# A change to a kernel

A Trainium2 kernel in Tile. Each change is traced through the code before it is run; then its result is given, and at the end why.

## The inputs

From the reference program:

~~~python
D_MODEL = 1024
BATCH = 1
SEQ = 1024
DEPTH = 2
GRID_W = 64
CTX_LEN = 256
N_FOURIER_GROUPS = 4
FOURIER_GROUP_DIM = D_MODEL // 8
FOURIER_WIDTH = N_FOURIER_GROUPS * FOURIER_GROUP_DIM
N_SGU_HEADS = 4
SGU_HEAD_DIM = D_MODEL // 8
SGU_WIDTH = N_SGU_HEADS * SGU_HEAD_DIM
CHUNK = 128
EVEN_IN_WIDTH = FOURIER_WIDTH + 2 * SGU_WIDTH
EVEN_OUT_WIDTH = FOURIER_WIDTH + SGU_WIDTH
NA_HEADS = 16
NA_HEAD_DIM = D_MODEL // NA_HEADS
WIN_H = 8
WIN_W = 16
D_FF = 2816
CONV_W = 3
N_MOD = 6
EPS = 1e-6
NEG_INF = -1e30
N_EVEN = (DEPTH + 1) // 2
N_ODD = DEPTH // 2
kernel_name = "hybrid_fourier_sgu_natten_dit"
_drawn_inputs = setup_inputs
def setup_inputs(seed: int = 0) -> dict:
    key = jax.random.key(seed)
    ks = jax.random.split(key, 24)
    nrm = jax.random.normal
    D = D_MODEL
    return {
        "x": nrm(ks[0], (BATCH, SEQ, D), jnp.float32),
        "c": nrm(ks[1], (BATCH, D), jnp.float32),
        "ctx": nrm(ks[2], (BATCH, CTX_LEN, D), jnp.float32),
        "c_ctx": nrm(ks[3], (D,), jnp.float32),
        "norm1_g": 1.0 + 0.1 * nrm(ks[4], (DEPTH, D), jnp.float32),
        "norm2_g": 1.0 + 0.1 * nrm(ks[5], (DEPTH, D), jnp.float32),
        "ada_w": 0.5 * D ** -0.5 * nrm(ks[6], (DEPTH, D, N_MOD * D), jnp.float32),
        "ada_b": 0.02 * nrm(ks[7], (DEPTH, N_MOD * D), jnp.float32),
        "even_w_in": D ** -0.5 * nrm(ks[8], (N_EVEN, D, EVEN_IN_WIDTH), jnp.float32),
        "even_w_s": CHUNK ** -0.5 * nrm(ks[9], (N_EVEN, N_SGU_HEADS, CHUNK, CHUNK), jnp.float32),
        "even_b_s": 1.0 + 0.1 * nrm(ks[10], (N_EVEN, N_SGU_HEADS, CHUNK), jnp.float32),
        "even_w_out": EVEN_OUT_WIDTH ** -0.5 * nrm(ks[11], (N_EVEN, EVEN_OUT_WIDTH, D), jnp.float32),
        "odd_w_qkv": D ** -0.5 * nrm(ks[12], (N_ODD, D, 3 * D), jnp.float32),
        "odd_q_g": 1.0 + 0.1 * nrm(ks[13], (N_ODD, NA_HEAD_DIM), jnp.float32),
        "odd_k_g": 1.0 + 0.1 * nrm(ks[14], (N_ODD, NA_HEAD_DIM), jnp.float32),
        "odd_rpb": 0.1 * nrm(ks[15], (N_ODD, NA_HEADS, 2 * WIN_H - 1, 2 * WIN_W - 1), jnp.float32),
        "odd_w_o": D ** -0.5 * nrm(ks[16], (N_ODD, D, D), jnp.float32),
        "ffn_w_up": D ** -0.5 * nrm(ks[17], (DEPTH, D, 2 * D_FF), jnp.float32),
        "ffn_conv_w": CONV_W ** -0.5 * nrm(ks[18], (DEPTH, CONV_W, D_FF), jnp.float32),
        "ffn_conv_b": 0.02 * nrm(ks[19], (DEPTH, D_FF), jnp.float32),
        "ffn_w_down": D_FF ** -0.5 * nrm(ks[20], (DEPTH, D_FF, D), jnp.float32),
    }
def setup_inputs(seed=0):
    import zlib
    import numpy as np
    out = dict(_drawn_inputs(seed))
    spreads = {}
    factors = {'ctx': 2.769,
     'even_b_s': 3.456,
     'odd_q_g': 8.0,
     'odd_k_g': 8.0,
     'odd_rpb': 29.066,
     'ffn_conv_b': 8.0}
    for name, (base, spread) in spreads.items():
        noise = np.random.default_rng([zlib.crc32(name.encode()), seed]).standard_normal(out[name].shape)
        drawn = base * np.exp(spread * noise) if base else spread * noise
        out[name] = __import__('jax').numpy.asarray(drawn.astype(out[name].dtype))
    for name, factor in factors.items():
        out[name] = (out[name] * factor).astype(out[name].dtype)
    return out
~~~

## The kernel

This version passes the check below. Parts that the changes do not touch are left out, as marked.

~~~python
import math
from contextlib import ExitStack
import concourse.bass as bass
import concourse.tile as tile
from concourse import mybir
from concourse.masks import make_identity
from concourse._compat import with_exitstack
F32 = mybir.dt.float32
F32R = mybir.dt.float32r
AF = mybir.ActivationFunctionType
ALU = mybir.AluOpType
PSUM = bass.MemoryType.PSUM
P = 128
D = 1024
KD = D // P
NL = 1024
NCX = 256
NMOD = 6
DFF = 2816
NF = DFF // P
HEADS = 16
HD = 64
NPAIR = HEADS // 2
EPS = 1e-6
GRID_W = 64
ROWS = 16
CB = 8
SPAR = 1
PASSES = ((0, 0), (0, 1), (1, 0))
def f32(ap):
    return ap.bitcast(F32)
class Net:
    def __init__(self, ctx, tc, a):
        self.ctx, self.tc, self.nc, self.a = ctx, tc, tc.nc, a
        self.uid = 0
    def nm(self, s):
        self.uid += 1
        return f"{s}_{self.uid}"
    def t(self, pool, shape, tag, dtype=F32, bufs=None):
        if bufs is None:
            bufs = self.psbufs.get(tag)
        kw = {} if bufs is None else {"bufs": bufs}
        return pool.tile(shape, dtype, tag=tag, name=self.nm(tag), **kw)
    def split(self, h, l, src):
        self.nc.scalar.activation(h, src, AF.Copy)
        self.nc.vector.tensor_tensor(l, src, f32(h), ALU.subtract)
    def weights(self, src):
        nc = self.nc
        raw = self.t(self.wpool, [P, KD, P], "wr", bufs=2)
        nc.sync.dma_start(raw, src.rearrange("(k p) n -> p k n", p=P))
        w = self.t(self.wpool, [P, 2, KD, P], "wh", F32R, bufs=2)
        self.split(w[:, 0], w[:, 1], raw)
        return lambda part, k: w[:, part, k, :]
    def ffn_weights(self, layer, pool, bufs):
        res = []
        for lo in (0, DFF):
            raw = self.t(self.wpool, [P, KD, P], "wr", bufs=2)
            self.nc.sync.dma_start(raw, self.a["ffn_w_up"][layer][:, lo:lo + P].rearrange("(k p) n -> p k n", p=P))
            ts = []
            for i in range(2):
                ts.append(self.t(pool, [P, 2, 4, P], "wd", F32R, bufs=bufs))
                self.split(ts[i][:, 0], ts[i][:, 1], raw[:, 4 * i:4 * i + 4])
            res.append(lambda part, k, ts=ts: ts[k // 4][:, part, k % 4, :])
        return res
    def proj(self, items, srcs, order=range(KD), by_block=False, hooks=None):
        nc = self.nc
        order = list(order)
        hooks = hooks or {}
        if by_block:
            for i, s in enumerate(srcs):
                some = [(w, outs[i:i + 1]) for w, outs in items if len(outs) > i]
                self.proj(some, [s], order, hooks=hooks if i == 0 else None)
            return
        for ki, k in enumerate(order):
            for w, outs in items:
                for pi, (wp, sp) in enumerate(PASSES):
                    for s, o in zip(srcs, outs):
                        nc.tensor.matmul(o, w(wp, k), s(k, sp),
                                         start=(ki == 0 and pi == 0),
                                         stop=(ki == len(order) - 1 and pi == 2))
            if ki in hooks:
                hooks[ki]()
    def mm3(self, out, l, r, first=True, last=True):
        nc = self.nc
        for i, (a, b) in enumerate(PASSES):
            nc.tensor.matmul(out, l[a], r[b], start=(first and i == 0), stop=(last and i == 2))
    def rows(self, sp):
        nc, a = self.nc, self.a
        cp = self.cpool
        self.ident = self.t(cp, [P, P], "ident")
        make_identity(nc, self.ident)
        self.sT = self.t(cp, [P, KD, 32], "sT")
        nc.gpsimd.memset(self.sT, 0.0)
        r1 = self.t(sp, [P, P], "r1")
        rows = [("c", a["c"].rearrange("b (k p) -> (b k) p", p=P)),
                ("cc", a["c_ctx"].rearrange("(k p) -> k p", p=P)),
                ("n1", a["norm1_g"].rearrange("l (k p) -> (l k) p", p=P)),
                ("n2", a["norm2_g"].rearrange("l (k p) -> (l k) p", p=P)),
                ("cb", a["ffn_conv_b"].rearrange("l (k p) -> (l k) p", p=P))]
        self.at = at = {}
        n = 0
        for i, (key, ap) in enumerate(rows):
            at[key] = n
            (nc.sync if i % 2 == 0 else nc.scalar).dma_start(r1[n:n + ap.shape[0], :], ap)
            n += ap.shape[0]
        r2 = self.t(sp, [P, P], "r2")
        nc.scalar.dma_start(r2[0:96, :], a["ada_b"].rearrange("l (k p) -> (l k) p", p=P))
        self.rws = [(r1, n), (r2, 96)]
    def setup(self, sp):
        nc, tc, a = self.nc, self.tc, self.a
        cp = self.cpool
        self.ones = self.t(cp, [P, P], "ones")
        nc.gpsimd.memset(self.ones, 1.0 / D)
        blk = self.t(sp, [P, P], "blkf")
        nc.gpsimd.memset(blk, 0.0)
        nc.gpsimd.memset(blk[0:HD, 0:HD], 1.0 / HD)
        nc.gpsimd.memset(blk[HD:P, HD:P], 1.0 / HD)
        self.blk = self.t(cp, [P, P], "blk", F32R)
        nc.vector.tensor_copy(self.blk, blk)
        self.eps = self.t(cp, [P, 1], "eps")
        nc.gpsimd.memset(self.eps, EPS)
        at = self.at
        r3 = self.t(sp, [P, P], "r3")
        nc.scalar.dma_start(r3[0:66, :], a["ffn_conv_w"][0].rearrange("w (k p) -> (w k) p", p=P))
        for i, g in enumerate(("odd_q_g", "odd_k_g")):
            nc.scalar.dma_start(r3[66 + i:67 + i, 0:HD], a[g])
            nc.scalar.dma_start(r3[66 + i:67 + i, HD:P], a[g])
        r4 = self.t(sp, [P, P], "r4")
        nc.scalar.dma_start(r4[0:66, :], a["ffn_conv_w"][1].rearrange("w (k p) -> (w k) p", p=P))
        self.rws += [(r3, 68), (r4, 66)]
        cols = []
        for r, m in self.rws:
            pt = self.t(self.ps, [P, 512], "pq")
            nc.tensor.transpose(pt[:, :m], r[:m, :], self.ident[:m, :m])
            c = self.t(cp, [P, m], f"cols{len(cols)}")
            nc.vector.tensor_copy(c, pt[:, :m])
            cols.append(c)
            if len(cols) == 1:
                nc.scalar.activation(self.sT[:, :, 0], c[:, 0:8], AF.Silu)
                nc.scalar.activation(self.sT[:, :, 1], c[:, 8:16], AF.Silu)
        k1, self.adab, c3, c4 = cols
        self.n1g = k1[:, at["n1"]:at["n1"] + 16]
        self.n2g = k1[:, at["n2"]:at["n2"] + 16]
        self.convb = k1[:, at["cb"]:at["cb"] + 44]
        self.convw = (c3[:, 0:66], c4[:, 0:66])
        self.kg = c3[:, 67:68]
        self.qg = self.t(cp, [P, 1], "qg")
        nc.vector.tensor_scalar(self.qg, c3[:, 66:67], -(HD ** -0.5), None, ALU.mult)
        self.mod = self.t(cp, [P, 2, 2, NMOD, KD], "mod")
        self.gs = self.t(cp, [P, 2, 2, 2, KD], "gs")
    def ada(self, layer, j, pool):
        nc, a = self.nc, self.a
        acc = self.t(self.ps, [P, 512], "pq")
        for k in range(KD):
            w = self.t(pool, [P, D], "adaw", bufs=3)
            nc.sync.dma_start(w, a["ada_w"][layer, k * P:(k + 1) * P, j * D:(j + 1) * D])
            for q in range(4):
                nc.tensor.matmul(acc[32 * q:32 * q + 32, 0:256], self.sT[:, k, :], w[:, 256 * q:256 * q + 256],
                                 start=(k == 0), stop=(k == KD - 1), tile_position=(0, 32 * q))
            yield
        m = self.t(self.cpool, [P, 256], "adam")
        nc.vector.tensor_copy(m, acc[:, 0:256])
        tr = self.t(self.ps, [P, 512], "pq")
        for b in range(2):
            nc.tensor.transpose(tr[:, b * P:(b + 1) * P], m[:, b * P:(b + 1) * P], self.ident)
        trv = tr[:, 0:256].rearrange("p (b q s) -> p s q b", b=2, q=4)
        bias = self.adab[:, layer * 48 + j * 8:layer * 48 + j * 8 + 8].rearrange("p (q b) -> p q b", b=2)
        for s in range(2):
            nc.vector.tensor_tensor(self.mod[:, layer, s, j, :].rearrange("p (q b) -> p q b", b=2),
                                    trv[:, s], bias, ALU.add)
        if j in (1, 4):
            n = 0 if j == 1 else 1
            g = (self.n1g if n == 0 else self.n2g)[:, layer * 8:layer * 8 + 8]
            for s in range(2):
                nc.vector.scalar_tensor_tensor(self.gs[:, layer, n, s, :], self.mod[:, layer, s, j, :], 1.0, g,
                                               ALU.add, ALU.mult)
        yield
    def spread(self, col, n):
        nc = self.nc
        pm = self.t(self.ps, [P, 512], "pq")
        for i in range(n):
            nc.tensor.matmul(pm[:, i * P:(i + 1) * P], col[:, i:i + 1].broadcast_to([P, P]), self.ident,
                             start=True, stop=True)
        return pm[:, :n * P]
    def colsum(self, x):
        n = x.shape[1] // P
        pm = self.t(self.ps, [P, 512], "pq")
        for i in range(n):
            self.nc.tensor.matmul(pm[:, i:i + 1], x[:, i * P:(i + 1) * P], self.ones[:, 0:1], start=True, stop=True)
        return pm[:, :n]
    def sq_add(self, k, acc, x, tmp):
        nc = self.nc
        nc.scalar.activation(acc if k == 0 else tmp, x, AF.Square)
        if 0 < k < KD - 1:
            nc.gpsimd.tensor_tensor(acc, acc, tmp, ALU.add)
    def presum(self, acc):
        pre = self.t(self.cpool, [P, 4], "pre", bufs=3)[:, :acc.shape[1] // P]
        self.nc.vector.tensor_copy(pre, self.colsum(acc))
        return pre
    def rstd_col(self, pre, last):
        nc = self.nc
        n = last.shape[1] // P
        col = self.t(self.cpool, [P, 4], "rcol", bufs=3)[:, :n]
        nc.vector.tensor_tensor(col, self.colsum(last), pre, ALU.add)
        nc.scalar.activation(col, col, AF.Sqrt, bias=self.eps)
        nc.vector.reciprocal(col, col)
        return col
    def rstd(self, pre, last, out):
        n = last.shape[1] // P
        self.nc.scalar.activation(out, self.spread(self.rstd_col(pre, last), n), AF.Copy)
    def finish(self, mats, srcs, blks, order, update, acc, tmps, norm):
        hooks = {}
        for i, ((c, st, xs, hs), src) in enumerate(zip(blks, srcs)):
            for e, w, outs in mats:
                self.proj([(w, [outs[i]])], [src], order, hooks=hooks)
                hooks = {}
                with self.tc.high_priority():
                    update(e, i, outs[i])
                    self.sq_add(e, acc[:, c], xs[e], tmps[e % 2][:, c])
            col = []
            def sums(c=c, col=col):
                with self.tc.high_priority():
                    col.append(self.rstd_col(self.presum(acc[:, c]), tmps[1][:, c]))
            def rest(i=i, c=c, col=col):
                with self.tc.high_priority():
                    self.nc.scalar.activation(acc[:, c], self.spread(col[0], col[0].shape[1]), AF.Copy)
                norm(i)
            hooks = {2: sums, 5: rest}
        return hooks
    def warm_sqrt(self):
        self.nc.scalar.activation(self.t(self.cpool, [P, 1], "warm"), self.eps, AF.Sqrt)
    def norm_block(self, xs, r, hs, layer, n, s, scratch):
# ... lines 233 to 236 left out
        ts = {}
        def scaled(k):
            ts[k] = scratch()[:, :w]
            nc.vector.scalar_tensor_tensor(ts[k], xs[k], gs[:, k:k + 1], r, ALU.mult, ALU.mult)
# ... lines 241 to 248 left out
    def norm_tiles(self, pool, T, bufs):
        a, b, c = (self.t(pool, [P, 2 * T], "act", F32R, bufs=bufs) for _ in range(3))
        ring = [c[:, i * 512:(i + 1) * 512] for i in range(2 * T // 512)]
        n = [0]
        def scratch():
            n[0] += 1
            return f32(ring[n[0] % len(ring)])
        return f32(a[:, 0:T]), (f32(a[:, T:]), f32(b[:, 0:T])), scratch
    def blocks(self, xl, xc, hl, hc):
        res = []
        for lo in (0, 512):
            c = slice(lo, lo + 512)
            res.append((c, 0, [x[:, c] for x in xl], hl and [[p[:, c] for p in h] for h in hl]))
        if xc is not None:
            res.append((slice(NL, NL + NCX), 1, xc, hc))
        return res
    def hl1(self, n=2):
        return [self.t(self.hpool, [P, NL], "hl", F32R) for _ in range(n)]
    def hc1(self, n=2):
        return [self.t(self.hcpool, [P, NCX], "hc", F32R, bufs=16) for _ in range(n)]
    def hl(self):
        return [self.hl1() for _ in range(KD)]
    def hc(self):
        return [self.hc1() for _ in range(KD)]
    def xl(self):
        return self.t(self.xpool, [P, NL], "xl")
    def xc(self):
        return self.t(self.xcpool, [P, NCX], "xc")
    def srcs(self, hl, hc=None):
        s = [lambda k, p: hl[k][p][:, 0:512], lambda k, p: hl[k][p][:, 512:1024]]
        return s + ([lambda k, p: hc[k][p]] if hc is not None else [])
    def ffn(self, layer, xl, xc, h, hc, pool, first, hooks, after=None, last=None):
# ... lines 281 to 283 left out
        T = NL + (NCX if both else 0)
        srcs = self.srcs(h, hc)
        acts, wds = {}, {}
        def segs(lat, cx):
            return [(lat, 0, NL)] + ([(cx, NL, NCX)] if both else [])
# ... lines 289 to 335 left out
        def down_mm(fs, d, blk):
            w = [wds[f][d // 4][:, :, d % 4] for f in fs]
            for i, f in enumerate(fs):
                for pi, (wp, sp) in enumerate(PASSES):
                    for o, lo, m in blk:
                        nc.tensor.matmul(o, w[i][:, wp, :], acts[f](sp, lo, m), start=(i == 0 and pi == 0),
                                         stop=(i == len(fs) - 1 and pi == 2))
# ... lines 343 to 361 left out
        def do_down_blocks(fs):
            for i, (c, s, xs, _) in enumerate(self.blocks(xl, xc, None, None)):
                for d in range(KD):
                    pd = self.t(self.ps, [P, NL], "ps")[:, :c.stop - c.start]
                    down_mm(fs, d, [(pd, c.start, c.stop - c.start)])
                    nc.vector.scalar_tensor_tensor(xs[d], pd, self.mod[:, layer, s, 5, d:d + 1], xs[d],
                                                   ALU.mult, ALU.add)
                    last(i, d)
            last(3, 1)
            last(3, 2)
# ... lines 372 to 387 left out
    def even(self, h, hc, ada, spill):
        nc, a, tc = self.nc, self.a, self.tc
        w_in = a["even_w_in"][0]
        G = 4
        srcs = self.srcs(h, hc)
        def filler():
            for _ in range(8):
                next(ada, None)
        def go(*cols):
            items, res = [], []
            for col in cols:
                pl = self.t(self.ps, [P, NL], "ps")
                pc = self.t(self.ps, [P, 512], "pq")
                items.append((self.weights(w_in[:, col * P:(col + 1) * P]),
                              [pl[:, 0:512], pl[:, 512:1024], pc[:, 0:NCX]]))
                res.append((pl, pc[:, 0:NCX]))
            self.proj(items, srcs, by_block=len(cols) > 1)
            return res
        ss = self.t(self.cpool, [P, G, 10], "ss")
        v = []
        with tc.tile_pool(name="sgu", bufs=1) as pool:
# ... lines 409 to 479 left out
        with tc.tile_pool(name="four", bufs=1) as pool:
# ... lines 481 to 528 left out
        def two(dtype):
            return self.t(opool, [P, 2, half], otag, dtype, **kw)
# ... lines 531 to 540 left out
        pm = self.t(self.ps, [P, 512], "pq")
# ... lines 542 to 546 left out
        st = [two(F32R), two(F32R)]
# ... lines 548 to 581 left out
    def headnorm(self, pk, n, g, pool):
        nc = self.nc
        sp = self.t(pool, [P, 2, n], f"hsp{n}", F32R, bufs=1)
# ... lines 585 to 588 left out
        def rest():
            pm = self.t(self.ps, [P, 512], "pq")[:, :n]
            for q in range(2):
                nc.tensor.matmul(pm, self.blk, sp[:, q], start=(q == 0), stop=(q == 1))
            nc.scalar.activation(r, pm, AF.Sqrt, bias=self.eps)
            nc.vector.reciprocal(r, r)
            nc.vector.scalar_tensor_tensor(r, pk, g, r, ALU.mult, ALU.mult)
            return r
        return rest
    def cols(self, ap):
        return ap.rearrange("p (r cb c) -> p cb r c", cb=CB, c=8)
    def percol(self, ap, lo):
        r0 = lo // GRID_W
        return ap.rearrange("p (cb r c) -> p cb r c", cb=CB, c=8)[:, :, r0:r0 + 8, :]
# ... lines 603 to 608 left out
            def latents(lo, norm):
                kn = norm()
                nc.scalar.activation(self.percol(o[:, 0, 0:NL], lo), self.cols(kn), AF.Copy)
                nc.vector.tensor_tensor(self.percol(o[:, 1, 0:NL], lo), self.cols(kn),
                                        self.percol(f32(o[:, 0, 0:NL]), lo), ALU.subtract)
                if lo == 512 and which == 0:
                    nc.sync.dma_start(self.qd[pr].rearrange("s p n -> p s n"), f32(o[:, :, 0:NL]))
            def context(norm):
                kn = norm()
                self.split(o[:, 0, NL:], o[:, 1, NL:], kn)
                nc.sync.dma_start(self.kd[pr].rearrange("s p n -> p s n"), f32(o))
# ... lines 620 to 644 left out
        def hooks():
            res = {i: f for i, f in zip((1, 3, 5) if len(todo) > 1 else (2,), todo[:3])}
            if len(todo) > 3:
                res[7] = lambda rest=todo[3:]: [f() for f in rest]
            return res
        todo = []
        for pr in range(NPAIR):
# ... lines 652 to 674 left out
        for c0 in range(0, 8, 2):
# ... lines 676 to 683 left out
    def att_begin(self, pool):
        nc, a = self.nc, self.a
        self.att0, self.att1 = pool, None
        self.bias = {}
        self.mi = self.t(pool, [P, 384], "maski")
        self.mr = self.t(pool, [P, P], "maskr")
        nc.sync.dma_start(self.mi, a["maski"])
        nc.sync.dma_start(self.mr, a["maskr"])
    def att_load(self, hd):
        nc = self.nc
        pr, e = hd // 2, hd % 2
        pool = (self.att0, self.att1)[e]
        sl = slice(e * HD, (e + 1) * HD)
        if hd < 2:
            self.bias[e] = self.t(pool, [P, 896 + 512], f"bias{e}")
            for lo in (384, 1152):
                nc.gpsimd.memset(self.bias[e][:, lo:lo + 256], 0.0)
        raw = self.t(self.att0, [P, ROWS, 3, 8], "braw")
        nc.sync.dma_start(raw.rearrange("p r k c -> p (r k c)"), self.bd[hd].rearrange("r c x -> (r c) x"))
        k = self.t(pool, [P, NL + NCX], f"k{e}", F32R)
        q = self.t(pool, [P, NL], f"q{e}", F32R)
        ql = self.t(pool, [HD, NL], f"ql{e}", F32R)
        v = self.t(pool, [P, 10, 2, HD], f"v{e}", F32R)
        for i in range(2):
            nc.sync.dma_start(f32(k[i * HD:(i + 1) * HD]), self.kd[pr, i, sl])
            nc.sync.dma_start(f32(q[i * HD:(i + 1) * HD]), self.qd[pr, 0, sl])
        nc.sync.dma_start(f32(ql), self.qd[pr, 1, sl])
        nc.sync.dma_start(f32(v).rearrange("p i s c -> p (i s c)"), self.vd[hd])
        b = self.bias[e]
        rk = raw.rearrange("p r k c -> p k r c")
        mi = self.mi.rearrange("p (k r c) -> p k r c", k=3, c=8)
        mr = self.mr.rearrange("p (r c) -> p r c", c=8).unsqueeze(1).broadcast_to([P, 2, ROWS, 8])
        for lo, n, k0, m in ((896, 2, 1, mr), (0, 3, 0, mi), (640, 2, 0, mr)):
            nc.gpsimd.tensor_tensor(b[:, lo:lo + n * P].rearrange("p (k r c) -> p k r c", k=n, c=8),
                                    rk[:, k0:k0 + n], m, ALU.add)
        return q, ql, k, v, b
    def attention(self, pool, first):
        nc = self.nc
        self.att1 = pool
        tiles, oo, of, st, ph, sums, todo, scaled = {0: first}, [], [], {}, {}, {}, [], []
        def keys(cb):
            loc = list(range(max(cb - 1, 0), min(cb + 2, CB)))
            return [8, 9] + loc if cb == CB - 1 else loc + [8, 9]
        def slots(cb):
            u = cb % 2
            ks = [cb + 1, cb - 1, cb] if u else [cb - 1, cb, cb + 1]
            return [k for k in ks if 0 <= k < CB] + [8, 9]
        def scores(hd, cb):
            if cb == 0 and hd + 1 < HEADS:
                tiles[hd + 1] = self.att_load(hd + 1)
            q, ql, k, v, b = tiles[hd]
            ks = keys(cb)
            s = self.t(self.ps, [P, NL], "st")
            c = slice(cb * P, (cb + 1) * P)
            if cb == CB - 1:
                runs = [(0, 8, 2), (256, cb - 1, 2)]
            else:
                n = len(ks) - 2
                runs = [(512 - n * P, ks[0], n), (512, 8, 2)]
            for lo, kt, n in runs:
                o = s[:, lo:lo + n * P]
                kc = slice(kt * P, (kt + n) * P)
                nc.tensor.matmul(o, q[:, c], k[:, kc], start=True, stop=False)
                nc.tensor.matmul(o, ql[:, c], k[0:HD, kc], start=False, stop=True)
            st[hd, cb] = s[:, runs[0][0]:runs[1][0] + runs[1][2] * P], b
            if todo and cb % 2 == SPAR:
                spread(s)
        def spread(s):
            pr, j, rb = todo.pop(0)
            for u in range(2):
                nc.tensor.transpose(s[:, 768 + u * P:768 + (u + 1) * P], rb[:, u], self.ident)
            scaled.append((pr, j, s))
        def biasmax(hd, cb):
            s, b = st[hd, cb]
            bo = 896 if cb == 0 else 384 if cb == CB - 1 else 0
            n = s.shape[1]
            t = self.t(pool, [P, 640], "t", bufs=3)
            m = self.t(pool, [P, 1], "m", bufs=4)
            nc.vector.tensor_tensor_reduce(out=t[:, :n], in0=s, in1=b[:, bo:bo + n], scale=1.0, scalar=3.0e38,
                                           op0=ALU.add, op1=ALU.min, accum_out=m)
            st[hd, cb] = t[:, :n], m
            scale()
        def expo(hd, cb):
            t, m = st[hd, cb]
            pr, e = hd // 2, hd % 2
            if e == 0 and cb == 0:
                sums[pr] = self.t(pool, [P, CB, 2], "sums", bufs=2)
            nc.scalar.activation(t, t, AF.Exp, bias=m, scale=-1.0, accum_out=sums[pr][:, cb, e:e + 1])
        def view(hd, cb):
            ks = slots(cb)
            return ph[hd, cb // 2][:, :, 5 - len(ks):, cb % 2], len(ks)
        def flip(hd, cb):
            t, _ = st[hd, cb]
            if cb % 2 == 0:
                ph[hd, cb // 2] = self.t(pool, [P, 2, 5, 2, P], "ph", F32R, bufs=2)
            tr = self.t(self.ps, [P, NL], "st")
            for i, kt in enumerate(slots(cb)):
                j = keys(cb).index(kt)
                nc.tensor.transpose(tr[:, i * P:(i + 1) * P], t[:, j * P:(j + 1) * P], self.ident)
            v, n = view(hd, cb)
            nc.scalar.activation(v[:, 0], tr[:, :n * P].rearrange("p (k q) -> p k q", q=P), AF.Copy)
            st[hd, cb] = tr, None
        def lows(hd, cb):
            tr, _ = st[hd, cb]
            v, n = view(hd, cb)
            nc.vector.tensor_tensor(v[:, 1], tr[:, :n * P].rearrange("p (k q) -> p k q", q=P), f32(v[:, 0]),
                                    ALU.subtract)
        def chunk(pr, j):
            return of[pr].rearrange("p (r cb c) -> p cb r c", cb=CB, c=8)[:, 2 * j:2 * j + 2]
        def values(hd, cb):
            if cb % 2 == 0:
                return
            tr = st.pop((hd, cb))[0]
            j = cb // 2
            p = ph.pop((hd, j))
            v = tiles[hd][3]
            pr, e = hd // 2, hd % 2
            if e == 0 and j == 0:
                oo.append(self.hl1())
                of.append(self.t(self.wpool, [P, NL], "wr", bufs=2))
            po = tr[:, 640:896]
            both = [(8, 3), (9, 4), (2 * j, 1), (2 * j + 1, 2)]
            one = [(kt, u) for u, kt in ((0, 2 * j - 1), (1, 2 * j + 2)) if 0 <= kt < CB]
            for n, (kt, i) in enumerate(both[:3]):
                nc.tensor.matmul(po, v[:, kt], p[:, 0, i], start=(n == 0), stop=False)
            for kt, u in one:
                o = po[:, u * P:(u + 1) * P]
                nc.tensor.matmul(o, v[:, kt], p[:, 0, 0, u], start=False, stop=False)
                nc.tensor.matmul(o[0:HD], v[:, kt, 0], p[:, 1, 0, u], start=False, stop=False)
            for kt, i in both:
                nc.tensor.matmul(po[0:HD], v[:, kt, 0], p[:, 1, i], start=False, stop=False)
            nc.tensor.matmul(po, v[:, both[3][0]], p[:, 0, both[3][1]], start=False, stop=True)
            low = self.t(pool, [P, 256], "low", bufs=1)
            nc.scalar.activation(low[HD:P], po[HD:P], AF.Copy)
            def four(ap):
                return ap.rearrange("p (u r c) -> p u r c", u=2, c=8)
            nc.vector.tensor_tensor(chunk(pr, j)[e * HD:(e + 1) * HD], four(po[0:HD]), four(low[HD:P]), ALU.add)
            if e == 1:
                rc = self.t(pool, [P, 2, 2], "rc", bufs=2)
                nc.vector.reciprocal(rc, sums[pr][:, 2 * j:2 * j + 2])
                rb = self.t(pool, [P, 2, P], "rb", bufs=1)
                nc.gpsimd.tensor_copy(rb.rearrange("p u (e c) -> p u e c", c=HD),
                                      rc.unsqueeze(3).broadcast_to([P, 2, 2, HD]))
                todo.append((pr, j, rb))
        def scale():
            if not scaled:
                return
            pr, j, s = scaled.pop()
            o = chunk(pr, j)
            nc.vector.tensor_tensor(o, o, s[:, 768:1024].rearrange("p (u r c) -> p u r c", u=2, c=8), ALU.mult)
            h = oo[pr][0].rearrange("p (r cb c) -> p cb r c", cb=CB, c=8)[:, 2 * j:2 * j + 2]
            nc.scalar.activation(h, o, AF.Copy)
            l = oo[pr][1].rearrange("p (r cb c) -> p cb r c", cb=CB, c=8)[:, 2 * j:2 * j + 2]
            nc.gpsimd.tensor_tensor(l, o, f32(h), ALU.subtract)
        units = [(hd, cb) for hd in range(HEADS) for cb in range(CB)]
        n = len(units)
        engines = mybir.EngineType
        stages = ((scores, 0), (flip, 2), (biasmax, 0), (expo, 0), (lows, 2), (values, 3))
        with self.tc.manual_schedule(engines={engines.PE, engines.DVE, engines.Activation}):
            for i in range(n + 3):
                for f, lag in stages:
                    if 0 <= i - lag < n:
                        f(*units[i - lag])
            while todo:
                spread(self.t(self.ps, [P, NL], "st"))
                scale()
        return oo
    def run(self, out):
        nc, tc, a = self.nc, self.tc, self.a
        dr = tc.dram_tile
        xd = dr([KD, P, NL + NCX], F32, name="xd")
        self.kd = dr([NPAIR, 2, P, NL + NCX], F32, name="kd")
        self.vd = dr([HEADS, P, 20 * HD], F32, name="vd")
        self.qd = dr([NPAIR, 2, P, NL], F32, name="qd")
        self.bd = dr([HEADS, ROWS, 8, 384], F32, name="bd")
        T = NL + NCX
        pool = tc.tile_pool
        self.psbufs = {"ps": 2, "pq": 4}
        self.cpool = self.ctx.enter_context(pool(name="cpool", bufs=1))
        self.wpool = self.ctx.enter_context(pool(name="wpool", bufs=2))
        self.hpool = self.ctx.enter_context(pool(name="hpool", bufs=16))
        with tc.using_default_side("right"):
# ... lines 866 to 871 left out
        mstack = ExitStack()
        mp = mstack.enter_context(pool(name="mix", bufs=1))
        with pool(name="psa", bufs=2, space=PSUM) as self.ps:
            xl, xc = [self.xl() for _ in range(KD)], [self.xc() for _ in range(KD)]
            a0 = ExitStack()
            acc = self.t(a0.enter_context(pool(name="acc0", bufs=1)), [P, T], "acc")
            with pool(name="start", bufs=1) as sp:
                xn = []
                ss = self.t(sp, [P, 10], "ssx")
                self.rows(sp)
                for i in range(10):
                    t = self.t(self.hpool, [P, D], "hl")
                    src = a["x"][0, i * P:(i + 1) * P, :] if i < 8 else a["ctx"][0, (i - 8) * P:(i - 7) * P, :]
                    (nc.scalar if i % 2 == 0 else nc.sync).dma_start(t, src)
                    xn.append(t)
                self.setup(sp)
                for i in range(10):
                    sq = self.t(self.hpool, [P, D], "hl")
                    nc.scalar.activation(sq, xn[i], AF.Square, accum_out=ss[:, i:i + 1])
                nc.scalar.activation(ss, ss, AF.Sqrt, bias=self.eps, scale=1.0 / D)
                nc.vector.reciprocal(ss, ss)
                for k in range(KD):
                    pt = self.t(self.ps, [P, NL], "ps")
                    pc = self.t(self.ps, [P, 512], "pq")
                    for i in range(10):
                        o = pt[:, i * P:(i + 1) * P] if i < 8 else pc[:, (i - 8) * P:(i - 7) * P]
                        nc.tensor.transpose(o, xn[i][:, k * P:(k + 1) * P], self.ident)
                    nc.vector.tensor_copy(xl[k], pt)
                    nc.vector.tensor_copy(xc[k], pc[:, 0:NCX])
                for lo, n in ((0, 4), (4, 4), (8, 2)):
                    nc.scalar.activation(acc[:, lo * P:(lo + n) * P], self.spread(ss[:, lo:lo + n], n), AF.Copy)
            with pool(name="n0", bufs=1) as npool:
                for j in (1, 0):
                    for _ in self.ada(0, j, mp):
                        pass
                h, hc = self.hl(), self.hc()
                for c, st, xs, hs in self.blocks(xl, xc, h, hc):
                    self.norm_block(xs, acc[:, c], hs, 0, 0, st, lambda: self.t(npool, [P, 512], "nt", bufs=16))
            def spill():
                for k in range(KD):
                    nc.sync.dma_start(xd[k, :, 0:NL], xl[k])
                    nc.sync.dma_start(xd[k, :, NL:], xc[k])
            a0.close()
            def rest():
                for layer, j in [(0, j) for j in (2, 3, 4, 5)] + [(1, j) for j in range(NMOD)]:
                    yield from self.ada(layer, j, mp)
            ada = rest()
            yl, yc = self.even(h, hc, ada, spill)
# ... lines 920 to 946 left out
                def update(e, i, out):
                    c, st, xs, hs = blks[i]
                    nc.vector.scalar_tensor_tensor(xs[e], out, self.mod[:, 0, st, 2, e:e + 1], xs[e],
                                                   ALU.mult, ALU.add)
# ... lines 951 to 961 left out
        self.psbufs = {"ps": 3, "pq": 2}
        with pool(name="psb", bufs=2, space=PSUM) as self.ps:
            state = {}
            def last(i, d):
# ... lines 966 to 972 left out
                def scratch():
                    state["n"] = (state["n"] + 1) % 4
                    return state["nt"][:, state["n"] * 512:(state["n"] + 1) * 512]
                blks = self.blocks(xl, xc, state["h"], state["hc"])
                if i < 3:
                    c, st, xs, hs = blks[i]
                    acc = state["acc"][:, c]
                    tmp = state["nt"][:, 2048:2560] if d == KD - 1 else state["tmp"][:, d % 2 * 512:]
                    self.sq_add(d, acc, xs[d], tmp[:, :acc.shape[1]])
                if i > 0 and 0 < d < 3:
                    c, st, xs, hs = blks[i - 1]
                    acc = state["acc"][:, c]
                    if d == 1:
                        state["pre"] = self.presum(acc)
                    else:
                        self.rstd(state["pre"], state["nt"][:, 2048:2048 + acc.shape[1]], acc)
                        if i == 3:
                            for c, st, xs, hs in blks:
                                self.norm_block(xs, state["acc"][:, c], hs, 1, 0, st, scratch)
            self.ffn(0, xl, xc, h, hc, fp, first, hooks, last=last)
            h, hc = state["h"], state["hc"]
            fstack.close()
            xcstack.close()
            att = ExitStack()
            with tc.using_default_side("right"):
                self.att_begin(att.enter_context(pool(name="att0", bufs=1)))
            first = []
            def ready(pr):
                if pr == 1:
                    first.append(self.att_load(0))
            with pool(name="qkv", bufs=1) as kp:
                self.qkv(h, hc, kp, ready)
        cstack.close()
        self.psbufs = {"st": 4}
        with pool(name="att", bufs=1) as ap, pool(name="psc", bufs=2, space=PSUM) as self.ps:
            o = self.attention(ap, first[0])
        att.close()
        self.psbufs = {"ps": 3, "pq": 2}
        with pool(name="psd", bufs=2, space=PSUM) as self.ps:
            with pool(name="ffn1", bufs=1) as fp:
                acc, tmps, scratch = self.norm_tiles(fp, NL, 4)
                self.warm_sqrt()
                items = []
                for d in range(KD):
# ... lines 1017 to 1022 left out
                    if final:
                        first = self.ffn_weights(1, fp, 6)
                        h = self.hl()
                    blks = self.blocks(xl, None, final and h, None)
                    def update(e, i, out):
                        xs = blks[i][2]
                        nc.vector.scalar_tensor_tensor(xs[e], out, self.mod[:, 1, 0, 2, e:e + 1], xs[e],
                                                       ALU.mult, ALU.add)
                    if final:
                        hooks = self.finish(
# ... lines 1033 to 1035 left out
                    self.proj([items[0][1:]], self.srcs(o))
                    for i, (c, st, xs, hs) in enumerate(blks):
                        update(d, i, items[0][2][i])
                        self.sq_add(d, acc[:, c], xs[d], tmps[d % 2][:, c])
                    items = []
                def emit(d):
                    pt = self.t(self.ps, [P, NL], "ps")
                    for i in range(8):
                        nc.tensor.transpose(pt[:, i * P:(i + 1) * P], xl[d][:, i * P:(i + 1) * P], self.ident)
                    ot = self.t(fp, [P, NL], "g", bufs=2)
                    nc.scalar.activation(ot, pt, AF.Copy)
                    nc.sync.dma_start(out[0].rearrange("(i p) n -> p i n", p=P)[:, :, d * P:(d + 1) * P],
                                      ot.rearrange("p (i n) -> p i n", n=P))
                self.ffn(1, xl, None, h, None, fp, first, hooks, after=emit)
@with_exitstack
def hybrid_backbone_kernel(ctx: ExitStack, tc: tile.TileContext, args, out):
    Net(ctx, tc, args).run(out)
# ... lines 1053 to 1055 left out
    ph = 2 * np.pi * np.outer(c, c) / P
# ... lines 1057 to 1059 left out
    ph = 2 * np.pi * (np.outer(l, l) % NL) / NL
    dftl = np.concatenate([np.cos(ph), np.sin(ph)], 1)
    l = np.arange(P)
    ph = 2 * np.pi * (np.outer(l, l) % NCX) / NCX
# ... lines 1064 to 1068 left out
    kt, rk, ck = np.arange(3)[None, :, None, None], np.arange(16)[None, None, :, None], np.arange(8)[None, None, None, :]
    r0 = np.clip(rq - 4, 0, 8)
    rows = (rk >= r0) & (rk < r0 + 8)
# ... lines 1072 to 1078 left out
_INS = ['x', 'c', 'ctx', 'c_ctx', 'norm1_g', 'norm2_g', 'ada_w', 'ada_b', 'even_w_in', 'even_w_s', 'even_b_s',
        'even_w_out', 'odd_w_qkv', 'odd_q_g', 'odd_k_g', 'odd_rpb', 'odd_w_o', 'ffn_w_up', 'ffn_conv_w',
        'ffn_conv_b', 'ffn_w_down']
_OUTS = [((1, 1024, 1024), 'float32')]
def kernel(**inputs):
# ... lines 1084 to 1090 left out
    for name, a in [(n, _np.ascontiguousarray(inputs[n])) for n in _INS] + list(_constants().items()):
        arrays[f"in_{name}_dram"] = a
        args[name] = nc.dram_tensor(f"in_{name}_dram", a.shape, _mybir.dt.from_np(a.dtype), kind="ExternalInput").ap()
    outs = []
    for i, (shape, dtype) in enumerate(_OUTS):
        dt = _mybir.dt.from_np(_np.dtype(dtype))
        outs.append(nc.dram_tensor(f"out_{i}_dram", shape, dt, kind="ExternalOutput").ap())
# ... lines 1098 to 1102 left out
~~~

## The check

Each version is built for the chip and then run in the instruction-level simulator with its race detector on. The run must end, and the outputs must be finite and agree with the reference within bounds. A version can fail by a data race, a semaphore race, a deadlock, NaN or inf, wrong values, a read of memory that it has not written, or a refusal by the build. The simulator fills memory that was never written with NaN and refuses most reads of bytes that still belong to an earlier tile. Tile gives a tile its slot at its first write; tiles of one tag take their slots in the order in which the code first writes them, while other ready work may be reordered; a deadlock over slots is found when the kernel is built. The race detector takes semaphore waits and drains, with what follows from them, as order. Queue order serves between TensorE's matmuls and transposes, except in the row-tile case below; on another engine it does not order a compute instruction's write after an earlier compute instruction's read, whatever the distance. It also counts as data races, when nothing orders them, two engines on one PSUM bank and 32-partition quadrant, reads included; two matmuls from different row tiles of one tiling mode into one bank and quadrant; and two Pool instructions in which different Q7 cores both read or both write the same 16 partitions, the cores being counted from each operand's start partition. A wait on an engine's compute instruction covers its earlier compute instructions. Most reads of SBUF or PSUM bytes last written under another tensor's name are refused, padding included.

## Change 1, to the kernel above

~~~diff
--- before.py
+++ after.py
@@ -25,7 +25,6 @@
 GRID_W = 64
 ROWS = 16
 CB = 8
-SPAR = 1
 PASSES = ((0, 0), (0, 1), (1, 0))
 def f32(ap):
     return ap.bitcast(F32)
@@ -84,12 +83,12 @@
         nc = self.nc
         for i, (a, b) in enumerate(PASSES):
             nc.tensor.matmul(out, l[a], r[b], start=(first and i == 0), stop=(last and i == 2))
-    def rows(self, sp):
+    def rows(self, sp, mp):
         nc, a = self.nc, self.a
         cp = self.cpool
         self.ident = self.t(cp, [P, P], "ident")
         make_identity(nc, self.ident)
-        self.sT = self.t(cp, [P, KD, 32], "sT")
+        self.sT = self.t(mp, [P, KD, 32], "sT")
         nc.gpsimd.memset(self.sT, 0.0)
         r1 = self.t(sp, [P, P], "r1")
         rows = [("c", a["c"].rearrange("b (k p) -> (b k) p", p=P)),
@@ -109,7 +108,7 @@
     def setup(self, sp):
         nc, tc, a = self.nc, self.tc, self.a
         cp = self.cpool
-        self.ones = self.t(cp, [P, P], "ones")
+        self.ones = self.t(cp, [P, 1], "ones")
         nc.gpsimd.memset(self.ones, 1.0 / D)
         blk = self.t(sp, [P, P], "blkf")
         nc.gpsimd.memset(blk, 0.0)
@@ -158,7 +157,7 @@
                 nc.tensor.matmul(acc[32 * q:32 * q + 32, 0:256], self.sT[:, k, :], w[:, 256 * q:256 * q + 256],
                                  start=(k == 0), stop=(k == KD - 1), tile_position=(0, 32 * q))
             yield
-        m = self.t(self.cpool, [P, 256], "adam")
+        m = self.t(pool, [P, 256], "adam", bufs=1)
         nc.vector.tensor_copy(m, acc[:, 0:256])
         tr = self.t(self.ps, [P, 512], "pq")
         for b in range(2):
@@ -186,7 +185,7 @@
         n = x.shape[1] // P
         pm = self.t(self.ps, [P, 512], "pq")
         for i in range(n):
-            self.nc.tensor.matmul(pm[:, i:i + 1], x[:, i * P:(i + 1) * P], self.ones[:, 0:1], start=True, stop=True)
+            self.nc.tensor.matmul(pm[:, i:i + 1], x[:, i * P:(i + 1) * P], self.ones, start=True, stop=True)
         return pm[:, :n]
     def sq_add(self, k, acc, x, tmp):
         nc = self.nc
@@ -720,7 +719,8 @@
     def attention(self, pool, first):
         nc = self.nc
         self.att1 = pool
-        tiles, oo, of, st, ph, sums, todo, scaled = {0: first}, [], [], {}, {}, {}, [], []
+        tiles, st, ph, sums = {0: first}, {}, {}, {}
+        oo, of, todo, wide, scaled, done, first_scores = [], [], [], [], [], [], []
         def keys(cb):
             loc = list(range(max(cb - 1, 0), min(cb + 2, CB)))
             return [8, 9] + loc if cb == CB - 1 else loc + [8, 9]
@@ -746,62 +746,54 @@
                 nc.tensor.matmul(o, q[:, c], k[:, kc], start=True, stop=False)
                 nc.tensor.matmul(o, ql[:, c], k[0:HD, kc], start=False, stop=True)
             st[hd, cb] = s[:, runs[0][0]:runs[1][0] + runs[1][2] * P], b
-            if todo and cb % 2 == SPAR:
-                spread(s)
-        def spread(s):
-            pr, j, rb = todo.pop(0)
-            for u in range(2):
-                nc.tensor.transpose(s[:, 768 + u * P:768 + (u + 1) * P], rb[:, u], self.ident)
-            scaled.append((pr, j, s))
+            if cb % 2 == 0:
+                first_scores[:] = [s]
         def biasmax(hd, cb):
             s, b = st[hd, cb]
             bo = 896 if cb == 0 else 384 if cb == CB - 1 else 0
             n = s.shape[1]
-            t = self.t(pool, [P, 640], "t", bufs=3)
+            t = self.t(pool, [P, 640], "t", bufs=4)
             m = self.t(pool, [P, 1], "m", bufs=4)
             nc.vector.tensor_tensor_reduce(out=t[:, :n], in0=s, in1=b[:, bo:bo + n], scale=1.0, scalar=3.0e38,
                                            op0=ALU.add, op1=ALU.min, accum_out=m)
             st[hd, cb] = t[:, :n], m
-            scale()
         def expo(hd, cb):
             t, m = st[hd, cb]
             pr, e = hd // 2, hd % 2
             if e == 0 and cb == 0:
                 sums[pr] = self.t(pool, [P, CB, 2], "sums", bufs=2)
             nc.scalar.activation(t, t, AF.Exp, bias=m, scale=-1.0, accum_out=sums[pr][:, cb, e:e + 1])
-        def view(hd, cb):
-            ks = slots(cb)
-            return ph[hd, cb // 2][:, :, 5 - len(ks):, cb % 2], len(ks)
         def flip(hd, cb):
             t, _ = st[hd, cb]
-            if cb % 2 == 0:
-                ph[hd, cb // 2] = self.t(pool, [P, 2, 5, 2, P], "ph", F32R, bufs=2)
-            tr = self.t(self.ps, [P, NL], "st")
+            j, u = cb // 2, cb % 2
+            if u == 0:
+                ph[hd, j] = self.t(pool, [P, 2, 5, 2, P], "ph", F32R, bufs=2), self.t(self.ps, [P, 512], "tx")
+            tl, tx = self.t(self.ps, [P, 512], "tl"), ph[hd, j][1]
             for i, kt in enumerate(slots(cb)):
-                j = keys(cb).index(kt)
-                nc.tensor.transpose(tr[:, i * P:(i + 1) * P], t[:, j * P:(j + 1) * P], self.ident)
-            v, n = view(hd, cb)
-            nc.scalar.activation(v[:, 0], tr[:, :n * P].rearrange("p (k q) -> p k q", q=P), AF.Copy)
-            st[hd, cb] = tr, None
-        def lows(hd, cb):
-            tr, _ = st[hd, cb]
-            v, n = view(hd, cb)
-            nc.vector.tensor_tensor(v[:, 1], tr[:, :n * P].rearrange("p (k q) -> p k q", q=P), f32(v[:, 0]),
-                                    ALU.subtract)
-        def chunk(pr, j):
-            return of[pr].rearrange("p (r cb c) -> p cb r c", cb=CB, c=8)[:, 2 * j:2 * j + 2]
-        def values(hd, cb):
-            if cb % 2 == 0:
-                return
-            tr = st.pop((hd, cb))[0]
-            j = cb // 2
-            p = ph.pop((hd, j))
+                src = t[:, keys(cb).index(kt) * P:(keys(cb).index(kt) + 1) * P]
+                o = tl[:, i * P:(i + 1) * P] if kt < 8 else tx[:, (2 * (kt - 8) + u) * P:(2 * (kt - 8) + u + 1) * P]
+                nc.tensor.transpose(o, src, self.ident)
+            n = len(slots(cb)) - 2
+            st[hd, cb] = tl[:, :n * P].rearrange("p (k q) -> p k q", q=P), ph[hd, j][0][:, :, 3 - n:3, u]
+        def high(hd, cb):
+            tl, v = st[hd, cb]
+            nc.scalar.activation(v[:, 0], tl, AF.Copy)
+        def low(hd, cb):
+            tl, v = st.pop((hd, cb))
+            nc.vector.tensor_tensor(v[:, 1], tl, f32(v[:, 0]), ALU.subtract)
+        def xparts(hd, j):
+            p, tx = ph[hd, j]
+            return [p[:, q, 3:5].rearrange("p k u q -> p (k u q)") for q in range(2)], tx
+        def highx(hd, j):
+            v, tx = xparts(hd, j)
+            nc.scalar.activation(v[0], tx, AF.Copy)
+        def lowx(hd, j):
+            v, tx = xparts(hd, j)
+            nc.vector.tensor_tensor(v[1], tx, f32(v[0]), ALU.subtract)
+        def values(hd, j):
+            p = ph.pop((hd, j))[0]
             v = tiles[hd][3]
-            pr, e = hd // 2, hd % 2
-            if e == 0 and j == 0:
-                oo.append(self.hl1())
-                of.append(self.t(self.wpool, [P, NL], "wr", bufs=2))
-            po = tr[:, 640:896]
+            po = self.t(self.ps, [P, 512], "po")[:, 0:256]
             both = [(8, 3), (9, 4), (2 * j, 1), (2 * j + 1, 2)]
             one = [(kt, u) for u, kt in ((0, 2 * j - 1), (1, 2 * j + 2)) if 0 <= kt < CB]
             for n, (kt, i) in enumerate(both[:3]):
@@ -813,40 +805,80 @@
             for kt, i in both:
                 nc.tensor.matmul(po[0:HD], v[:, kt, 0], p[:, 1, i], start=False, stop=False)
             nc.tensor.matmul(po, v[:, both[3][0]], p[:, 0, both[3][1]], start=False, stop=True)
-            low = self.t(pool, [P, 256], "low", bufs=1)
-            nc.scalar.activation(low[HD:P], po[HD:P], AF.Copy)
-            def four(ap):
-                return ap.rearrange("p (u r c) -> p u r c", u=2, c=8)
-            nc.vector.tensor_tensor(chunk(pr, j)[e * HD:(e + 1) * HD], four(po[0:HD]), four(low[HD:P]), ALU.add)
+            st[hd, j, "o"] = po
+        def upper(hd, j):
+            po = st[hd, j, "o"]
+            lo = self.t(pool, [P, 256], "low", bufs=1)
+            nc.scalar.activation(lo[HD:P], po[HD:P], AF.Copy)
+            st[hd, j, "o"] = po, lo
+        def four(ap):
+            return ap.rearrange("p (u r c) -> p u r c", u=2, c=8)
+        def chunk(t, j):
+            return t.rearrange("p (r cb c) -> p cb r c", cb=CB, c=8)[:, 2 * j:2 * j + 2]
+        def add(hd, j):
+            po, lo = st.pop((hd, j, "o"))
+            pr, e = hd // 2, hd % 2
+            if e == 0 and j == 0:
+                oo.append(self.hl1())
+                of.append(self.t(self.wpool, [P, NL], "wr", bufs=2))
+            nc.vector.tensor_tensor(chunk(of[pr], j)[e * HD:(e + 1) * HD], four(po[0:HD]), four(lo[HD:P]), ALU.add)
             if e == 1:
-                rc = self.t(pool, [P, 2, 2], "rc", bufs=2)
+                rc = self.t(pool, [P, 2, 2], "rc", bufs=4)
                 nc.vector.reciprocal(rc, sums[pr][:, 2 * j:2 * j + 2])
-                rb = self.t(pool, [P, 2, P], "rb", bufs=1)
-                nc.gpsimd.tensor_copy(rb.rearrange("p u (e c) -> p u e c", c=HD),
-                                      rc.unsqueeze(3).broadcast_to([P, 2, 2, HD]))
-                todo.append((pr, j, rb))
+                todo.append((pr, j, rc))
+        def widen():
+            pr, j, rc = todo.pop(0)
+            rb = self.t(pool, [P, 2, P], "rb", bufs=1)
+            nc.gpsimd.tensor_copy(rb.rearrange("p u (e c) -> p u e c", c=HD),
+                                  rc.unsqueeze(3).broadcast_to([P, 2, 2, HD]))
+            wide.append((pr, j, rb))
+        def spread(s):
+            pr, j, rb = wide.pop()
+            for u in range(2):
+                nc.tensor.transpose(s[:, 768 + u * P:768 + (u + 1) * P], rb[:, u], self.ident)
+            scaled.append((pr, j, s))
         def scale():
-            if not scaled:
-                return
             pr, j, s = scaled.pop()
-            o = chunk(pr, j)
-            nc.vector.tensor_tensor(o, o, s[:, 768:1024].rearrange("p (u r c) -> p u r c", u=2, c=8), ALU.mult)
-            h = oo[pr][0].rearrange("p (r cb c) -> p cb r c", cb=CB, c=8)[:, 2 * j:2 * j + 2]
+            o = chunk(of[pr], j)
+            nc.vector.tensor_tensor(o, o, four(s[:, 768:1024]), ALU.mult)
+            done.append((pr, j))
+        def split():
+            pr, j = done.pop()
+            o, h, l = (chunk(t, j) for t in (of[pr], oo[pr][0], oo[pr][1]))
             nc.scalar.activation(h, o, AF.Copy)
-            l = oo[pr][1].rearrange("p (r cb c) -> p cb r c", cb=CB, c=8)[:, 2 * j:2 * j + 2]
             nc.gpsimd.tensor_tensor(l, o, f32(h), ALU.subtract)
-        units = [(hd, cb) for hd in range(HEADS) for cb in range(CB)]
-        n = len(units)
+        order = (('S0', 0), ('w1', 3), ('H0', 1), ('L1', 4), ('R0', 0), ('F0', 2), ('T1', 1), ('E0', 1), ('F1', 2), ('A1', 4), ('T0', 0), ('c0', 2), ('S1', 0), ('X1', 2), ('V1', 3), ('M0', 0), ('w0', 2), ('c1', 2), ('E1', 1), ('Y1', 2))
+        unit = dict(S=scores, T=biasmax, E=expo, F=flip, c=high, w=low)
+        pair = dict(X=highx, Y=lowx, V=values, L=upper, A=add)
+        pairs = [(hd, j) for hd in range(HEADS) for j in range(CB // 2)]
+        n = len(pairs)
         engines = mybir.EngineType
-        stages = ((scores, 0), (flip, 2), (biasmax, 0), (expo, 0), (lows, 2), (values, 3))
         with self.tc.manual_schedule(engines={engines.PE, engines.DVE, engines.Activation}):
-            for i in range(n + 3):
-                for f, lag in stages:
-                    if 0 <= i - lag < n:
-                        f(*units[i - lag])
-            while todo:
+            for i in range(n + max(lag for _, lag in order)):
+                if i % 2 == 1 and todo:
+                    widen()
+                for f, lag in order:
+                    if f[0] == "R":
+                        if i < n and wide and i % 2 == 0:
+                            spread(first_scores[0])
+                    elif f[0] == "M":
+                        if scaled:
+                            scale()
+                    elif f[0] == "H":
+                        if done:
+                            split()
+                    elif 0 <= i - lag < n:
+                        hd, j = pairs[i - lag]
+                        if f[0] in unit:
+                            unit[f[0]](hd, 2 * j + int(f[1]))
+                        else:
+                            pair[f[0]](hd, j)
+            while todo or wide:
+                if not wide:
+                    widen()
                 spread(self.t(self.ps, [P, NL], "st"))
                 scale()
+                split()
         return oo
     def run(self, out):
         nc, tc, a = self.nc, self.tc, self.a
@@ -878,7 +910,7 @@
             with pool(name="start", bufs=1) as sp:
                 xn = []
                 ss = self.t(sp, [P, 10], "ssx")
-                self.rows(sp)
+                self.rows(sp, mp)
                 for i in range(10):
                     t = self.t(self.hpool, [P, D], "hl")
                     src = a["x"][0, i * P:(i + 1) * P, :] if i < 8 else a["ctx"][0, (i - 8) * P:(i - 7) * P, :]
@@ -1003,7 +1035,7 @@
             with pool(name="qkv", bufs=1) as kp:
                 self.qkv(h, hc, kp, ready)
         cstack.close()
-        self.psbufs = {"st": 4}
+        self.psbufs = {"st": 2, "tl": 2, "tx": 1, "po": 1}
         with pool(name="att", bufs=1) as ap, pool(name="psc", bufs=2, space=PSUM) as self.ps:
             o = self.attention(ap, first[0])
         att.close()
~~~

### Trace

1. The diff, in order.
   - `SPAR` goes.
   - `rows` takes `mp`, and `sT` moves from `cpool` to `mp`.
   - `ones` shrinks to [P,1]; `colsum` uses it whole.
   - `adam` moves to the ada pool with bufs=1.
   - `attention` gets new lists. `scores` only records `first_scores`. `t` goes to 4 slots.
   - `flip` now writes PSUM tags `tl` and `tx`. `high`, `low`, `highx`, `lowx` fill `ph`. `values` writes tag `po`.
   - `upper`/`add` merge the halves. `rc` has 4 slots. `widen` writes `rb` (1 slot). `spread`, `scale`, `split` follow.
   - A table `order` with lags replaces `stages`, and a tail loop drains `todo` and `wide`.
   - `psbufs` becomes st 2, tl 2, tx 1, po 1.

2. Small tiles. `self.ones` is [P,1], and the matmul `x[...], self.ones` yields one column, as the old slice did. `sT` is written by a memset and by two `Silu` activations in `setup`, before the first `ada`, which receives the same `mp`. `adam` is written by `tensor_copy` and read by two transposes, once per generator, so one slot suffices. Where `mstack` closes is left out.

3. PSUM room. `st` is [P,1024] fp32 = 4096 B = 2 banks, times 2 = 4. `tl` adds 2, `tx` 1, `po` 1. That is 8 of 8 banks, matching the Trainium skill's count of eight 2 KiB banks per partition. SBUF grows by one `t` (2560 B) and two `rc`, and loses about the same through `sT`, `adam` and `ones`. The total depends on left-out pools and cannot be formed.

4. Does `flip` place tiles as `values` expects? For cb=0, `slots` gives [0,1,8,9], n=2, so `ph` indices 1 and 2 hold keys 0 and 1. For cb=7, [6,7,8,9] puts 6 and 7 at 1 and 2. For cb=3 (odd), [4,2,3] fill 0, 1, 2. Keys 8 and 9 go to `tx` columns (2(kt-8)+u)·128, the order of "p k u q" over `p[:, q, 3:5]`. These match `both` and `one`.

5. Slot order in a middle trip i, pairs being (hd, j).
   - `st`: S0(i) takes the slot of S0(i-1), read by T0 and M0 in trip i-1. S1(i) takes that of S1(i-1), read by T1 earlier in trip i.
   - `t`: unit 2i reuses unit 2i-4, last read by F0 (lag 2) earlier in the trip. Unit 2i-1 reuses 2i-5, read by F1 in trip i-1.
   - `tl`: F1(i-2) reuses the tile of pair i-3, u=1, whose last reader `w1` precedes it. F0's predecessor ended with `w0` in trip i-1.
   - `tx`: its predecessor ended with Y1 in trip i-1.
   - `po`: V1(i-3) follows L1 and A1 of pair i-4 in the same trip.
   - `ph`: pair i-2 is first written at c0. Pair i-4 was last read at V1 in trip i-1.
   
   All these waits point backward in code, so none closes a cycle.

6. PSUM sharing in `st`. Scores end by column 768 and `spread` writes 768:1024, in the same bank as 512:768. R0 comes before T0, and M0 after it; the tile's bank dependencies order PE before DVE. No two engines are left unordered there.

7. `todo`, `wide` and `rb` in the early trips. `add` appends for odd heads only. Head 1 is pairs 4..7, so A1 (lag 4) appends in trips 8, 9, 10, 11. `if i % 2 == 1 and todo: widen()` fires at 9, 11, 13, 15. R0 needs `i < n and wide and i % 2 == 0`, so it fires at 10, 12, 14, 16. Each `rb` is read before the next is written. The four `rc` slots are reused at 16..19, after reads at 9, 11, 13, 15. `done` gets one entry at M0 and H0 empties it next trip.

8. Does the alternation hold at the end? n = 16·4 = 64, and the loop runs `range(64 + 4)`, trips 0..67. Head 13 is pairs 52..55, appended in trips 56..59 as (6,0)..(6,3). `widen` takes them at 57, 59, 61, 63. R0 spreads at 58, 60, 62. At trip 64 the test `i < n` is 64 < 64, false. So (6,3) stays in `wide` with its `rb` unread.

9. Head 15 is pairs 60..63, appended in trips 64..67. At trip 65 `todo` = [(7,0)] and `widen` runs again, although `wide` is not empty. At trip 67 it runs for (7,1). After the main loop `wide` = [(6,3), (7,0), (7,1)] and `todo` = [(7,2), (7,3)]. Three `rb` tiles are outstanding, while the line says `self.t(pool, [P, 2, P], "rb", bufs=1)`.

10. Could the late `widen` copies simply wait? The Pool engine is not in `manual_schedule`, so the copy for (7,0) may be held until the `rb` of (6,3) is released. That release needs its two transposes in `spread`. The question is then the order in which the tail loop asks for them.

11. The tail: `while todo or wide`, `wide` is full, so `spread(self.t(self.ps, [P, NL], "st"))` executes `pr, j, rb = wide.pop()`. That takes the last entry, (7,1), not the oldest. The PE sequence is therefore the transposes of (7,1), then (7,0), then (6,3).
    - The (7,1) transposes wait for the Pool copy into `rb`(7,1).
    - That first write comes after the first write of `rb`(7,0) on the same tag, and needs the single slot.
    - `rb`(7,0) needs the slot still held by `rb`(6,3).
    - `rb`(6,3) is released only after its transposes, which stand behind those of (7,1) and (7,0) on PE.
    
    The circle is closed.

12. Can reordering open the circle? PE is among the manually scheduled engines, so its code order is kept. Even apart from that, the transposes of (7,1) are the first writes of their `st` tile, and the `st` tile for (6,3) is allocated two `spread` calls later; tiles of one tag are first written in code order. No schedule puts (6,3) first.

13. Remaining places. `sums` (2 slots) is last read at lag 4, well before pair pr+2. The "wr" tile of pair pr is first written in trip 8pr+4, while pair pr-2 had its last `split` in trip 8pr+1. `low` alternates L1, A1. The K/Q/V loads for head hd+1 reuse head hd-1's slots; `values` of that head ends in trip 4hd+2, before S0 needs the new ones in trip 4hd+4. No second fault shows.

14. Weighing. The slot circle on `rb` follows from constants alone and holds on every schedule, and it is found while the kernel is built, before any run could show a race or a value. The only rival is SBUF space, whose total is not available and whose net growth is about a hundred bytes. The forecast is a deadlock over the `rb` slot in the last trips.

Verdict before the run: it deadlocks (chance of passing: 4 in 100).

### Result

The version deadlocked.

~~~text
DeadlockException: Deadlock detected!
Tile wr_2325_16570 (needed by I-16571, InstDMACopy from kernel.py::49) is waiting for a slot of tag 'wr' of pool 'wpool' (bufs=2); all of that tag's slots are held by wr_2134_15742, wr_2247_16217.
Tile rb_2299_16457 (needed by I-16458, InstTensorCopy from kernel.py::832) is waiting for a slot of tag 'rb' of pool 'att' (bufs=1); all of that tag's slots are held by rb_2277_16358.
If the tiles on a line above must be live at the same time, raise bufs= for their tag or give some of them another tag.
  line 1130, in kernel: with _tile.TileContext(nc) as tc:
~~~

## Trying a fix

Steps 8, 9 and 11 found it: held rb_2277_16358 is (6,3)'s, and waiting rb_2299_16457, for the copy I-16458, is (7,0)'s. The held wr_2134_15742 and wr_2247_16217 are `of[6]` and `of[7]`, so wr_2325_16570 only follows. `widen` must wait until `wide` is empty.

~~~diff
--- before.py
+++ after.py
@@ -856,5 +856,5 @@
         with self.tc.manual_schedule(engines={engines.PE, engines.DVE, engines.Activation}):
             for i in range(n + max(lag for _, lag in order)):
-                if i % 2 == 1 and todo:
+                if i % 2 == 1 and todo and not wide:
                     widen()
                 for f, lag in order:
~~~

With the gate, trips 65 and 67 add nothing: the tail starts with `wide` = [(6,3)] and four entries in `todo`, and each `spread` precedes the next `widen`. `wide` never exceeds one entry, so `pop()` is harmless. Earlier trips are unchanged. The four `rc` of head 15 fit four slots, since head 13's were read by trip 63. What remains is a race or an SBUF total; the recounted slots and banks make either unlikely. Chance of passing: 84 in 100.

The patched version gave wrong values.

~~~text
output 0 (1, 1024, 1024): relative error 2.124e-02 (under 2e-2 is asked for); farthest at (0, 571, 282): -0.6167699694633484 for 0.4099853038787842
~~~

### A second try, on top of the first

The run shows the first fault gone: the build completes, and a second one, which the deadlock hid, appears. The error is 2.124e-02 against 2e-2, farthest at row 571, whose grid column 571 - 8·64 = 59 lies in column block 59 // 8 = 7. `self.bias[e]` is one lasting tile per parity, not a new tile per head. `scores(hd, 0)` calls `att_load(hd + 1)`, which rewrites the bias of parity (hd + 1) % 2 in trip 4hd at S0. Change 1 put T1 at lag 1, so `biasmax(hd - 1, 7)` comes later in that trip and adds the bias of head hd + 1. Heads 0 to 13 lose block 7 thus. The load must follow T1. S1 stands behind it in `order`, so loading at cb == 1 does that without a second bias slot.

~~~diff
--- before.py
+++ after.py
@@ -730,5 +730,5 @@
             return [k for k in ks if 0 <= k < CB] + [8, 9]
         def scores(hd, cb):
-            if cb == 0 and hd + 1 < HEADS:
+            if cb == 1 and hd + 1 < HEADS:
                 tiles[hd + 1] = self.att_load(hd + 1)
             q, ql, k, v, b = tiles[hd]
~~~

In trip 4hd the order becomes T1 of head hd - 1, then the load at S1, so the bias write waits for that read. The new `tiles` entry is first used in trip 4hd + 4. The K, Q and V slots come free by trip 4hd + 2, so no circle arises, and no space is added. The other lasting tiles of `att_load`, `mi` and `mr`, are only read there. A smaller value fault or a race is the remaining risk. Chance of passing: 91 in 100.

The patched version passed the check.

The pass confirms both gates together; the second hunk was not run alone, nor was the patched version run on a chip. It cures both faults; the copies made in trips 65 and 67 move to the tail loop, and each load loses part of its lead. The first try's "What remains is a race or an SBUF total" is false: wrong values remained. Its "`widen` must wait until `wide` is empty" is too strong: by the code, oldest-first `wide.pop(0)` would also open the circle (not run).

## Why change 1 failed

The slot of a one-slot tag must be released before the next tile of that tag is written, by the message and the check's text, so a list of one-slot tiles read on an engine whose code order is kept has to be drained oldest first. In the kernel before the change, `todo.pop(0)` took the oldest first.

The second fault has another rule. A tile rewritten in place has no new slot to part its old contents from its new ones. Tile keeps the order in which the code writes and reads it, so a read placed after the rewrite gets the new data, without a race. Here the rewrite covers columns 640 to 896 of the bias, and `biasmax` for cb=7 reads 384 to 896. Before the change `biasmax` had lag 0, so the read of unit (hd-1, 7) came a trip before the load in `scores(hd, 0)`.

On a chip. The build stops while the instructions are being ordered, so no program exists and nothing reaches a chip.

The trace in hindsight. The forecast of a deadlock was right, and steps 8, 9 and 11 decided it; their trips and entries recount correctly.

Step 13 is false in "No second fault shows". It followed the K, Q and V slots of `att_load` but not `self.bias[e]`, which has no slot to wait for. The run after the first try showed that fault as wrong values. Step 14's "The only rival is SBUF space" is false for the same reason.

Space stayed open in step 3, and the pass of the patched version settles it.

To carry over. When stages get different lags, run the drain trips with the real guards and check that a one-slot tag never has two tiles waiting on a list popped from its end. Also check that a tile rewritten in place is not refilled before a lagged stage has read it.
